# A change to a kernel

A Trainium2 kernel in Tile for eight cores. Each change is traced through the code before it is run; then its result is given, and at the end why.

## The inputs

From the reference program:

~~~python
D_MODEL = 1024
BATCH = 1
SEQ = 512
DEPTH = 2
GRID_W = 64
CTX_LEN = 256
HEAD_DIM = 64
A_HEADS = D_MODEL // 128
A_KV_HEADS = A_HEADS // 4
A_GROUP = A_HEADS // A_KV_HEADS
B_HEADS = D_MODEL // 256
B_VDIM = 2 * HEAD_DIM
A_WIDTH = A_HEADS * HEAD_DIM
B_WIDTH = B_HEADS * B_VDIM
D_MIX = A_WIDTH + B_WIDTH
A_Q = A_HEADS * HEAD_DIM
A_KV = A_KV_HEADS * HEAD_DIM
B_QK = B_HEADS * 2 * HEAD_DIM
B_V = B_HEADS * B_VDIM
COL_SIZES = (A_Q, A_KV, A_KV, B_QK, B_QK, B_V)
D_IN = sum(COL_SIZES)
D_FF = ((8 * D_MODEL // 3 + 127) // 128) * 128
CONV_W = 3
Q_BLOCK = 128
ROPE_THETA = 10000.0
EPS = 1e-6
kernel_name = "hybrid_gqa_diffattn_convffn_dit"
_drawn_inputs = setup_float32
def setup_float32(seed: int = 0) -> dict:
    key = jax.random.key(0)
    ks = jax.random.split(key, 24)
    f32 = jnp.float32
    nrm = lambda k, shape, s: jax.random.normal(k, shape, f32) * s
    return {
        "x": nrm(ks[0], (BATCH, SEQ, D_MODEL), 1.0),
        "c": nrm(ks[1], (BATCH, D_MODEL), 1.0),
        "ctx": nrm(ks[2], (BATCH, CTX_LEN, D_MODEL), 1.0),
        "c_ctx": nrm(ks[3], (D_MODEL,), 1.0),
        "w_ada": nrm(ks[4], (DEPTH, D_MODEL, 6 * D_MODEL), 0.3 * D_MODEL ** -0.5),
        "b_ada": nrm(ks[5], (DEPTH, 6 * D_MODEL), 0.02),
        "g_attn": 1.0 + nrm(ks[6], (DEPTH, D_MODEL), 0.02),
        "w_in": nrm(ks[7], (DEPTH, D_MODEL, D_IN), D_MODEL ** -0.5),
        "g_qa": 1.0 + nrm(ks[8], (DEPTH, HEAD_DIM), 0.02),
        "g_ka": 1.0 + nrm(ks[9], (DEPTH, HEAD_DIM), 0.02),
        "lam_q1": nrm(ks[10], (DEPTH, HEAD_DIM), 0.1),
        "lam_k1": nrm(ks[11], (DEPTH, HEAD_DIM), 0.1),
        "lam_q2": nrm(ks[12], (DEPTH, HEAD_DIM), 0.1),
        "lam_k2": nrm(ks[13], (DEPTH, HEAD_DIM), 0.1),
        "g_sub": 1.0 + nrm(ks[14], (DEPTH, B_VDIM), 0.02),
        "w_o": nrm(ks[15], (DEPTH, D_MIX, D_MODEL), D_MIX ** -0.5),
        "g_ffn": 1.0 + nrm(ks[16], (DEPTH, D_MODEL), 0.02),
        "w_up": nrm(ks[17], (DEPTH, D_MODEL, 2 * D_FF), D_MODEL ** -0.5),
        "conv_w": nrm(ks[18], (DEPTH, CONV_W, 2 * D_FF), CONV_W ** -0.5),
        "conv_b": nrm(ks[19], (DEPTH, 2 * D_FF), 0.02),
        "w_down": nrm(ks[20], (DEPTH, D_FF, D_MODEL), D_FF ** -0.5),
        "g_final": 1.0 + nrm(ks[21], (D_MODEL,), 0.02),
    }
def setup_float32(seed=0):
    import zlib
    import numpy as np
    out = dict(_drawn_inputs(seed))
    spreads = {}
    factors = {'g_attn': 8.0,
     'g_qa': 8.0,
     'g_ka': 8.0,
     'lam_q1': 8.0,
     'lam_k1': 8.0,
     'lam_q2': 4.483,
     'lam_k2': 3.747,
     'g_sub': 8.0,
     'g_ffn': 8.0,
     'conv_b': 8.0,
     'g_final': 2.742}
    for name, (base, spread) in spreads.items():
        noise = np.random.default_rng([zlib.crc32(name.encode()), seed]).standard_normal(out[name].shape)
        drawn = base * np.exp(spread * noise) if base else spread * noise
        out[name] = __import__('jax').numpy.asarray(drawn.astype(out[name].dtype))
    for name, factor in factors.items():
        out[name] = (out[name] * factor).astype(out[name].dtype)
    return out
def setup_inputs():
    return {k: jnp.asarray(v).astype(jnp.bfloat16) for k, v in setup_float32(0).items()}
~~~

## The kernel

This version passes the check below. Parts that the changes do not touch are left out, as marked.

~~~python
import math
import numpy as np
import ml_dtypes
from concourse import mybir
import concourse.bass as bass
BF = mybir.dt.bfloat16
F32 = mybir.dt.float32
HF = mybir.dt.float16
YS = 1.0 / 16
AF = mybir.ActivationFunctionType
ALU = mybir.AluOpType
AX = mybir.AxisListType
G = [list(range(8))]
EPS = 1e-6
D = 1024
NL, NCX = 512, 256
FF = 2816
FS = 352
CT = [(0, 128), (128, 128), (256, 96)]
def input_shard_spec():
    return {}
def _tables():
# ... lines 23 to 40 left out
    cb = np.concatenate([ident, blk, rt, sel.reshape(128, 256)], axis=1)
    rows = NL // 64
    row = np.repeat(np.arange(rows, dtype=np.float32), 64)
    col = np.tile(np.arange(64, dtype=np.float32), rows)
# ... lines 45 to 52 left out
def kernel(tc, ins, outs):
    nc = tc.nc
    out = outs[0]
    V, S, P = nc.vector, nc.scalar, nc.gpsimd
    strict, prev = [False], [None]
    class PE:
        def _do(self, f, a, k):
            i = f(*a, **k)
            if strict[0] and prev[0] is not None:
                tc.add_manual_dep(i.ins, prev[0].ins.name, mybir.DependencyInfo(
                    mybir.DependencyClass.NoSync, mybir.DependencyReason.DATA), reason="order")
            prev[0] = i
            return i
        def matmul(self, *a, **k):
            return self._do(nc.tensor.matmul, a, k)
        def transpose(self, *a, **k):
            return self._do(nc.tensor.transpose, a, k)
    T = PE()
# ... lines 71 to 83 left out
    with es:
# ... lines 85 to 87 left out
        def sb(name, shape, dt=BF):
            return pool.tile(shape, dt, name=name)
        def tmp(tag, shape, dt=BF, bufs=2):
            n = int(np.prod(shape[1:]))
            tg, full, nb = tag, shape, bufs
            if tag not in ("y", "ss", "pT", "aT", "dg", "dgb", "sm", "nm", "b0", "b8", "bv", "lk", "rl", "nr", "nrc", "nw"):
                if dt == F32:
                    tg, nb, w = "f", 6, 512
                elif n > 512:
                    tg, nb, w = "k", 6, 768
                else:
                    tg, nb, w = "h", 6, 512
                t = wk.tile([128, w], dt, name=tag, tag=tg, bufs=nb)
                v = t[0:shape[0], 0:n]
                if len(shape) == 3:
                    v = v.rearrange("p (a b) -> p a b", a=shape[1])
                return v
            if tag in ("lk", "bv"):
                nb = 1
            return wk.tile(shape, dt, name=tag, tag=tag, bufs=nb)
        bank = pp.tile([128, 8, 512], F32, name="bank")
        nxt = [0, None]
        pinned = set()
        def psum(shape, dt, nb):
            b = nxt[0]
            while b + nb > 8 or any(x in pinned for x in range(b, b + nb)):
                b = 0 if b + nb >= 8 else b + 1
            nxt[0] = (b + nb) % 8
            nxt[1] = set(range(b, b + nb))
            v = bank[0:shape[0], b:b + nb, :].rearrange("p b f -> p (b f)")
            if dt != F32:
                v = v.bitcast(dt)
            v = v[:, 0:int(np.prod(shape[1:]))]
            if len(shape) == 3:
                v = v.rearrange("p (a b) -> p a b", a=shape[1])
            return v
        def ps(shape=(128, 512), dt=F32):
            return psum(shape, dt, 1)
        def psb(shape, dt=F32):
            return psum(shape, dt, 2)
        e0 = sb("e0", [128, 8, 4], F32)
# ... lines 129 to 134 left out
        st_c = [sb(f"st_c{i}", [128, 8, 2], F32) for i in range(2)]
        hl0, hl1 = sb("hx", [128, 8, 512], HF), sb("hy", [128, 8, 512], HF)
        hc0, hc1 = sb("hxc", [128, 8, 256], HF), sb("hyc", [128, 8, 256], HF)
        h_l = [hl1, hl1, hl0]
        h_c = [hc1, hc1]
# ... lines 140 to 150 left out
        def pool_op(i):
            if trig[0] is not None:
                after(i, trig[0], sync=False)
            return i
        def ld(o, i, eng=None):
            return (eng or nc.sync).dma_start(out=o, in_=i)
        def after(x, y, sync=True):
            tc.add_manual_dep(x.ins, y.ins.name, mybir.DependencyInfo(
                mybir.DependencyClass.Sync if sync else mybir.DependencyClass.NoSync, mybir.DependencyReason.DATA), reason="order")
# ... lines 160 to 173 left out
        cb = sb("cb", [128, 640])
        late = []
        def ldx(t):
            return ld(xt[:, t, :], ins["x"][0, t * 128:(t + 1) * 128, :] if t < 4 else ins["ctx"][0, (t - 4) * 128:(t - 3) * 128, :])
# ... lines 178 to 240 left out
        def load_o(l):
            return [ld(wo[l][:], ins["w_o"][l, :, bass.ds(pid * 128, 128)].rearrange("(k p) f -> p k f", p=128))]
        def load_u(l):
            return [ld(wu[l][:, k2 * 4:k2 * 4 + 4, gv, :],
                       ins["w_up"][l, k2 * 512:(k2 + 1) * 512, bass.ds(pid * FS + gv * FF, FS)].rearrange("(k p) f -> p k f", p=128))
                    for gv in range(2) for k2 in range(2)]
        def load_d(l):
            return [ld(wd[l][0:w, i, :], ins["w_down"][l, bass.ds(pid * FS + o, w), :]) for i, (o, w) in enumerate(CT)]
# ... lines 249 to 269 left out
        after(act_last, first_tbl, sync=False)
        silv = sil[:].rearrange("p (t k) -> p t k", t=2)
        def nl_tables(behind):
            i = nc.scalar.preload_act_table_set("natural_log_exp_and_others")
            after(i, behind, sync=False)
        nl_tables(act_last)
        def silu_tables(behind):
            i = nc.scalar.preload_act_table_set("silu_and_others")
            after(i, behind, sync=False)
        def warm(n):
            p_ = ps()
            for _ in range(n):
                T.matmul(p_[:], ident, cb[:, 0:512], start=True, stop=True)
        def bcast(dst, src, **kw):
            s = sems.pop(0)
            dst, src = (x if isinstance(x, bass.AP) else x[:] for x in (dst, src))
            n = cc.remote_dma_broadcast_einops(dst, src, remote_sem=s, **kw)
            cc.wait_inc(s, n, acquire=[dst])
            trig[0] = cc.last_trigger
        def ag(dst, src):
            n = len((src if isinstance(src, bass.AP) else src[:]).shape)
            ax = " ".join("abcd"[:n - 1])
            return bcast(dst, src, repeat=f"R p {ax} -> S p R {ax}")
        def ada(w, nj, dst, nm):
            p = ps([128, nj * 2])
            for j in range(nj):
                for k in range(8):
                    T.matmul(p[:, j * 2:j * 2 + 2], w[:, k, j * 128:(j + 1) * 128], silv[:, :, k], start=(k == 0), stop=(k == 7))
            s = sb(nm, [128, nj * 2], F32)
            ev = V.tensor_copy(s[:], p[:])
            ag(dst, s)
            return ev
        ev0 = ada(wa0, 2, e0, "se0")
        for i_ in late:
            after(i_, ev0)
        pr = ps([128, 16], BF)
# ... lines 306 to 312 left out
        mod = sb("mod", [128, 96, 2], F32)
        def mod_in(buf, lo, n):
            V.tensor_tensor(mod[:, lo:lo + n, :], buf[:].rearrange("p r (j t) -> p (r j) t", t=2),
                            bT[:, lo:lo + n].unsqueeze(2).broadcast_to([128, n, 2]), ALU.add)
        mod_in(e0, 0, 16)
        gsc0 = sb("gsc0", [128, 8, 2], F32)
        V.scalar_tensor_tensor(gsc0[:], mod[:, 8:16, :], 1.0, cola[:, 0:8].unsqueeze(2).broadcast_to([128, 8, 2]), ALU.add, ALU.mult)
        shb = [[None, None], [None, None]]
        def mk_sh(l, v, nm):
            t = sb(nm, [128, 8, 2], HF)
            V.tensor_copy(t[:], mod[:, l * 48 + v * 8:l * 48 + v * 8 + 8, :])
            return t
# ... lines 325 to 328 left out
        for t in range(6):
            j = tmp("junkf", [128, 512], F32).bitcast(BF)
            if t % 2 == 0:
                S.activation(j, xt[:, t, :], AF.Square, accum_out=ssq[:, t:t + 1])
            else:
                V.scalar_tensor_tensor(j, xt[:, t, :], 1.0, xt[:, t, :], ALU.mult, ALU.mult, accum_out=ssq[:, t:t + 1])
                r_ = slice(t - 1, t + 1)
                rl = tmp("rl", [128, 2], F32)
                S.activation(rl[:, 0:2], ssq[:, r_], AF.Ln, scale=1.0 / D, bias=eps_ap)
                S.activation(rs0[:, r_], rl[:, 0:2], AF.Exp, scale=-0.5)
                for t_ in (t - 1, t):
                    V.tensor_scalar(xnt[t_ // 2][:, t_ % 2, :], xt[:, t_, :], rs0[:, t_:t_ + 1], None, ALU.mult)
        ld(wa2, ins["w_ada"][1, :, bass.ds(pid * 768, 768)].rearrange("(k p) f -> p k f", p=128))
        load_o(1)
        for nh in range(2):
            ld(gfin[nh * 32:nh * 32 + 32, :], ins["g_final"][nh * 512:nh * 512 + 512].partition_broadcast(32))
        pts = [psb([128, 2, 1024], HF) for _ in range(3)]
        def x_tr(p_, c, t):
            T.transpose(p_[:, c % 2, t * 128:(t + 1) * 128], xnt[t // 2][:, t % 2, c * 128:(c + 1) * 128], identh[:])
        def x_ev(p_, c):
            if c % 8 in (1, 4, 7):
                S.activation(hl0[:, c, :], p_[:, c % 2, 0:512], AF.Identity, scale=gsc0[:, c, 0:1])
                S.activation(hc0[:, c, :], p_[:, c % 2, 512:768], AF.Identity, scale=gsc0[:, c, 1:2])
            else:
                V.tensor_scalar(hl0[:, c, :], p_[:, c % 2, 0:512], gsc0[:, c, 0:1], None, ALU.mult)
                V.tensor_scalar(hc0[:, c, :], p_[:, c % 2, 512:768], gsc0[:, c, 1:2], None, ALU.mult)
# ... lines 355 to 357 left out
        for c in range(6):
            x_ev(pts[c // 2], c)
        pts.append(psb([128, 2, 1024], HF))
        for t in range(6):
            for c in (6, 7):
# ... lines 363 to 372 left out
        def rope_tabs(l):
            m_ = {}
            for nm, src, col in (("rk", rt, 2 + l), ("dk", ident, 2 + l), ("rq", rt, l), ("dq", ident, l)):
                m_[nm] = sb(f"{nm}{l}", [128, 128], HF)
                pool_op(P.tensor_scalar(m_[nm][:], src, colq[:, col:col + 1], None, ALU.mult))
            rtabs.append(m_)
        rth = sb("rth", [128, 128], HF)
        V.tensor_copy(rth[:], rt)
        rope_tabs(0)
        kTt = {a: sb("kT" + a, [128, 768], HF) for a in "ab"}
        qTt = {a: sb("qT" + a, [128, 384], HF) for a in "ab"}
        alt = sb("al", [128, 2, 256], HF)
        act = sb("act", [128, 3, 768])
        sdl = xbig[:, 0:4, :].rearrange("p a (b f) -> p (a b) f", b=2)
        sdc = xbig[:, 4:6, :].rearrange("p a (b f) -> p (a b) f", b=4)
        vAB = sb("vAB", [128, 6, 192], HF)
        def qkv_pre(l, behind=None):
            W = win[l]
            sh = shb[l][0]
            names = ["ak", "bk", "aq", "bq"]
            pb0 = ps([128, 8])
            for i in (1, 3, 0, 2):
                n = names[i]
                for k in range(8):
                    T.matmul(pb0[:, i * 2:i * 2 + 2], W[n][:, k, :], sh[:, k, :], start=(k == 0), stop=(k == 7))
            b0 = tmp("b0", [128, 4, 2], F32)
            ev = V.tensor_copy(b0[:].rearrange("p a t -> p (a t)"), pb0[:])
            if behind:
                after(ev, behind(), sync=False)
            b8 = tmp("b8", [128, 2], F32)
            V.tensor_scalar(b8[:], b0[:, 3, :], 0.125, None, ALU.mult)
            return b0, b8
        def qkv(l, hl, hc, hook=None, pre=None):
            last = l == 1
            W = win[l]
            sh = shb[l][0]
            b0, b8 = pre if pre else qkv_pre(l)
            kbs, rb = {}, {}
            def norms(sq, n, nm, pm=None):
                pm = psb([128, 768]) if pm is None else pm
                for lo in range(0, n, 512):
                    hi = min(n, lo + 512)
                    T.matmul(pm[:, lo:hi], blk, sq[:, lo:hi], start=True, stop=True)
                lk = tmp(nm, [128, n], F32)
                S.activation(lk[:, 0:n], pm[:, 0:n], AF.Ln, bias=eps_ap)
                S.activation(lk[:, 0:n], lk[:, 0:n], AF.Exp, scale=-0.5)
                return lk
            def rope_b():
                pk, kb = pkb[0], kbs["b"]
                prots = [ps([128, 512]), ps([128, 256])]
                for (lo, n, bi, co, si, dst) in ((0, 512, 1, cs[:, 0, 0:512], cs[:, 1, 0:512], kTt["b"]), (512, 256, 3, cs[:, 0, 512:768], cs[:, 1, 512:768], qTt["b"])):
                    prot = prots.pop(0)
                    T.matmul(prot[:], rth[:], kb[:, lo:lo + n], start=True, stop=True)
                    t1 = tmp("t1", [128, 512], F32)
                    t2 = tmp("t2", [128, 512], F32)
                    V.scalar_tensor_tensor(t1[:, 0:n], pk[:, lo:lo + n], b0[:, bi, 0:1], co, ALU.add, ALU.mult)
                    V.tensor_tensor(t2[:, 0:n], prot[:], si, ALU.mult)
                    V.tensor_tensor(dst[:, 0:n], t1[:, 0:n], t2[:, 0:n], ALU.add)
            pkb = []
            def rope_v(a):
                kc, ks = tmp("kc", [128, 768], HF), tmp("ks", [128, 768], HF)
                V.tensor_tensor(kc[:], kbs[a][:], cs[:, 0], ALU.mult)
                V.tensor_tensor(ks[:], kbs[a][:], cs[:, 1], ALU.mult)
                rb[a] = kc, ks
            def rope_p(a, lk=None):
                kc, ks = rb[a]
                pr_ = psb([128, 768])
                m_ = rtabs[l]
                for lo, hi, r_, d_ in ((0, 512, "rk", "dk"), (512, 768, "rq", "dq")):
                    r_, d_ = (m_[r_][:], m_[d_][:]) if a == "a" else (rth[:], identh[:])
                    T.matmul(pr_[:, lo:hi], d_, kc[:, lo:hi], start=True, stop=False)
                    T.matmul(pr_[:, lo:hi], r_, ks[:, lo:hi], start=False, stop=True)
                if a == "a":
                    V.tensor_tensor(kTt[a][:, 0:512], pr_[:, 0:512], lk[:, 0:512], ALU.mult)
                    V.tensor_tensor(qTt[a][:, 0:256], pr_[:, 512:768], lk[:, 512:768], ALU.mult)
                else:
                    S.activation(kTt[a][:, 0:512], pr_[:, 0:512], AF.Copy)
                    S.activation(qTt[a][:, 0:256], pr_[:, 512:768], AF.Copy)
            for a in "ba":
                i = 0 if a == "a" else 1
                if a == "a" and last:
                    hook("mid")
                pk = psb([128, 768])
                if a == "b":
                    pkb.append(pk)
                pinned.update(nxt[1])
                if a == "a":
                    pin_ = pin_ | nxt[1]
                else:
                    pin_ = set(nxt[1])
                for k in range(8):
                    T.matmul(pk[:, 0:512], W[a + "k"][:, k, :], hl[:, k, :], start=(k == 0), stop=(k == 7))
                    if a == "a" and last and k == 4:
                        hook("mid2")
                if a == "a":
                    rope_b()
                    pinned.difference_update(pin_)
                for k in range(8):
                    T.matmul(pk[:, 512:768], W[a + "q"][:, k, :], hl[:, k, bass.ds(half_pe * 256, 256)], start=(k == 0), stop=(k == 7))
                kb = kbs[a] = tmp("kb", [128, 768], HF)
                S.activation(kb[:, 0:512], pk[:, 0:512], AF.Identity, bias=b0[:, i, 0:1])
                S.activation(kb[:, 512:768], pk[:, 512:768], AF.Identity, bias=b0[:, i + 2, 0:1])
                if a == "a":
                    sq = tmp("sqk", [128, 768])
                    S.activation(sq[:, 0:512], pk[:, 0:512], AF.Square, bias=b0[:, 0, 0:1])
                    S.activation(sq[:, 512:768], pk[:, 512:768], AF.Square, bias=b0[:, 2, 0:1])
                if a == "a":
                    rope_v(a)
            m = 256 if last else 384
            def ctx_part(a):
                i = 0 if a == "a" else 1
                pc = ps([128, 384])
                for k in range(8):
                    T.matmul(pc[:, 0:256], W[a + "k"][:, k, :], hc[:, k, :], start=(k == 0), stop=(k == 7))
                if not last:
                    for k in range(8):
                        T.matmul(pc[:, 256:384], W[a + "q"][:, k, :], hc[:, k, bass.ds(half_pe * 128, 128)], start=(k == 0), stop=(k == 7))
                if a == "b":
                    S.activation(kTt[a][:, 512:768], pc[:, 0:256], AF.Identity, bias=b0[:, 1, 1:2])
                    if not last:
                        S.activation(qTt[a][:, 256:384], pc[:, 256:384], AF.Identity, bias=b8[:, 1:2], scale=0.125)
                else:
                    cb_ = tmp("kcb", [128, 384], HF)
                    sc_ = tmp("sqc", [128, 384])
                    S.activation(sc_[:, 0:256], pc[:, 0:256], AF.Square, bias=b0[:, 0, 1:2])
                    V.tensor_scalar(cb_[:, 0:256], pc[:, 0:256], b0[:, 0, 1:2], colq[:, 2 + l:3 + l], ALU.add, ALU.mult)
                    if not last:
                        S.activation(sc_[:, 256:384], pc[:, 256:384], AF.Square, bias=b0[:, 2, 1:2])
                        V.tensor_scalar(cb_[:, 256:384], pc[:, 256:384], b0[:, 2, 1:2], gq8[:, l:l + 1], ALU.add, ALU.mult)
                    def fin_():
                        lc = norms(sc_, m, "lq", pc if last else ps([128, m]))
                        V.tensor_tensor(kTt[a][:, 512:768], cb_[:, 0:256], lc[:, 0:256], ALU.mult)
                        if not last:
                            V.tensor_tensor(qTt[a][:, 256:384], cb_[:, 256:384], lc[:, 256:384], ALU.mult)
                    return fin_
            def vbias():
                bv = tmp("bv", [128, 2, 192], F32)
                pbv = ps([128, 2, 192])
                for t in range(2):
                    for k in range(8):
                        T.matmul(pbv[:, t, :], sh[:, k, t:t + 1].broadcast_to([128, 128]), W["v"][:, k, :], start=(k == 0), stop=(k == 7))
                V.tensor_copy(bv[:], pbv[:])
                return bv
            def values(ts):
                for t in ts:
                    pv = ps([128, 2, 192])
                    for j in range(2):
                        tt = t + j
                        for k in range(8):
                            lhs = hl[:, k, tt * 128:(tt + 1) * 128] if tt < 4 else hc[:, k, (tt - 4) * 128:(tt - 3) * 128]
                            T.matmul(pv[:, j, :], lhs, W["v"][:, k, :], start=(k == 0), stop=(k == 7))
                    V.tensor_tensor(vAB[:, t:t + 2, :], pv[:], bvt[0][:, 0 if t < 4 else 1, :].unsqueeze(1).broadcast_to([128, 2, 192]), ALU.add)
            bvt = []
            if last:
                rope_p("a", norms(sq, 768, "lk"))
                nxt[0] = 4
                bvt.append(vbias())
                values([0])
                nxt[0] = 0
                hook("ctx")
                nxt[0] = 4
                values([2])
                nxt[0] = 6
                ctx_part("b")
                fin_ = ctx_part("a")
                hb = attend_S(l, "b", 0, 2, 0, None, [0])
                fin_()
                hb = attend_S(l, "b", 0, 2, 0, hb, [1])
                nxt[0] = 0
                ha = attend_S(l, "a", 0, 2, 0, None, [0])
                ha = attend_S(l, "a", 0, 2, 0, ha, [1])
                aTb = attend_T(l, "b", hb, [0], 0, None, True)
                values([4])
                nxt[0] = 4
                attend_T(l, "b", hb, [1], 0, aTb, True)
                nxt[0] = 0
                aTa = attend_T(l, "a", ha, [0], 0)
            else:
                ctx_part("b")
                hook("lam")
                hb = attend_S(l, "b", 0, 2, 0, None, [0])
                rope_p("a", norms(sq, 768, "lk"))
                fin_ = ctx_part("a")
                hb = attend_S(l, "b", 0, 2, 0, hb, [1])
                hook(0)
                fin_()
                bvt.append(vbias())
                ha = attend_S(l, "a", 0, 2, 0, None, [0])
                values([0])
                aTb = attend_T(l, "b", hb, [0], 0)
                values([2])
                ha = attend_S(l, "a", 0, 2, 0, ha, [1])
                values([4])
                attend_T(l, "b", hb, [1], 0, aTb)
                aTa = attend_T(l, "a", ha, [0], 0)
                hook(1)
            pb_ = attend_P(l, "b", aTb, 2, 0, alt, True)
            attend_T(l, "a", ha, [1], 0, aTa)
            pb_()
            attend_P(l, "a", aTa, 2, 0, alt)
            ag(ra_l[l], alt)
        force = []
        last_exp, last_al = [None], [None]
        def attend_S(l, a, q0, nqt, k0, st=None, qts=None):
            kn = 768 - k0
            if st is None:
                st = {}, {}, tmp("sm", [128, 4], F32, 4), tmp("nm", [128, 4], F32, 4)
            pt, dg, sm, nm = st
            for qt in (range(nqt) if qts is None else qts):
                pss = [psb([128, kn]) for _ in range(2)]
                for lo in range(0, kn, 512):
                    hi = min(kn, lo + 512)
                    for j in range(2):
                        r = slice(j * 64, j * 64 + 64)
                        mm = T.matmul(pss[j][:, lo:hi], qTt[a][r, q0 + qt * 128:q0 + (qt + 1) * 128], kTt[a][r, k0 + lo:k0 + hi], start=True, stop=True)
                        if force:
                            after(mm, force.pop(), sync=False)
                for j in range(2):
                    x = qt * 2 + j
                    V.reduce_max(nm[:, x:x + 1], pss[j][:], axis=AX.X, negate=True)
                    pt[j, qt] = tmp("pT", [128, 768], HF, 8)
                    last_exp[0] = S.activation(pt[j, qt][:, 0:kn], pss[j][:], AF.Exp, bias=nm[:, x:x + 1], accum_out=sm[:, x:x + 1])
                V.reciprocal(sm[:, qt * 2:qt * 2 + 2], sm[:, qt * 2:qt * 2 + 2])
                for j in range(2):
                    x = qt * 2 + j
                    if a == "b" and j == 1:
                        dg[j, qt] = tmp("dgb", [128, 128], BF, 2)
                        (P if nqt == 2 else V).tensor_scalar(dg[j, qt][:], ident, sm[:, x:x + 1], nlam[:, l:l + 1], ALU.mult, ALU.mult)
                    else:
                        dg[j, qt] = tmp("dg", [128, 128], HF, 6)
                        (V if a == "a" or nqt == 1 else P).tensor_scalar(dg[j, qt][:], ident, sm[:, x:x + 1], None, ALU.mult)
            return st
        def attend_O(l, a, ptdg, q0, nqt, k0, dst):
            attend_P(l, a, attend_T(l, a, ptdg, range(nqt), k0), nqt, k0, dst)
        def attend_T(l, a, ptdg, qts, k0, aT=None, ev=False):
            pt, dg = ptdg[0:2]
            nk = 6 - k0 // 128
            if aT is None:
                aT = {j: tmp("aT", [128, 6, 256], HF if a == "a" else BF, 3) for j in range(2 if a == "a" else 1)}
            for qt in qts:
                for j in aT:
                    p_ = psb([128, nk, 128])
                    for i in range(nk):
                        c = i * 128
                        if a == "a":
                            T.matmul(p_[:, i, :], pt[j, qt][:, c:c + 128], dg[j, qt][:], start=True, stop=True)
                        else:
                            T.matmul(p_[:, i, :], pt[0, qt][:, c:c + 128], dg[0, qt][:], start=True, stop=False)
                            T.matmul(p_[:, i, :], pt[1, qt][:, c:c + 128], dg[1, qt][:], start=False, stop=True)
                    o_ = aT[j][:, 0:nk, qt * 128:(qt + 1) * 128]
                    if j == 1 or ev:
                        V.tensor_copy(o_, p_[:])
                    else:
                        S.activation(o_, p_[:], AF.Copy)
            return aT
        def attend_P(l, a, aT, nqt, k0, dst, split=False):
            qn = nqt * 128
            kts = list(range(k0 // 128, 6))
            nk = len(kts)
            if a == "a":
                po = ps([128, qn])
                for j in range(2):
                    for i, kt in enumerate(kts):
                        T.matmul(po[j * 64:(j + 1) * 64, :], vAB[:, kt, 0:64], aT[j][:, i, 0:qn], start=(i == 0), stop=(i == nk - 1))
                S.activation(dst[:, 0, :], po[:], AF.Copy)
            else:
                po = ps([128, qn])
                pin_ = nxt[1]
                for i, kt in enumerate(kts):
                    T.matmul(po[:], vAB[:, kt, 64:192], aT[0][:, i, 0:qn], start=(i == 0), stop=(i == nk - 1))
                sq = tmp("sqd", [128, 256])
                S.activation(sq[:, 0:qn], po[:], AF.Square)
                pm = ps([128, qn])
                if split:
                    pin_ = nxt[1] | pin_
                    pinned.update(pin_)
                def tail():
                    if split:
                        pinned.difference_update(pin_)
                    T.matmul(pm[:], o128[:], sq[:, 0:qn], start=True, stop=True)
                    rs = tmp("rsd", [128, 256], F32)
                    S.activation(rs[:, 0:qn], pm[:], AF.Ln, bias=eps_ap)
                    last_exp[0] = S.activation(rs[:, 0:qn], rs[:, 0:qn], AF.Exp, scale=-0.5)
                    last_al[0] = V.scalar_tensor_tensor(dst[:, 1, :], po[:], gsub[:, l:l + 1], rs[:, 0:qn], ALU.mult, ALU.mult)
                if split:
                    return tail
                tail()
        def wo_proj(l, buf, o, n, t):
            ph = [ps([128, 256]) for _ in range(n // 256)]
            for lo in range(0, n, 256):
                for c in range(8):
                    h, ab = c % 4, c // 4
                    w_ = 2 if n == 256 else 1
                    r0 = 2 * h + lo // 256
                    T.matmul(ph[lo // 256][:], wo[l][:, c, :], buf[:, r0:r0 + w_, ab, :], start=(c == 0), stop=(c == 7))
                V.scalar_tensor_tensor(xres[:, o + lo:o + lo + 256], ph[lo // 256][:], own[l][:, 2, t:t + 1], xres[:, o + lo:o + lo + 256], ALU.mult, ALU.add)
        def send_y(o, n, scale, hdst, sdst, nm):
            sq = tmp("sqy", [128, 512])
            y = tmp("y", [128, n], HF)
            for lo in range(0, n, 256):
                S.activation(sq[:, lo:lo + 256], xres[:, o + lo:o + lo + 256], AF.Square)
                V.tensor_scalar(y[:, lo:lo + 256], xres[:, o + lo:o + lo + 256], scale, None, ALU.mult)
            return lambda: send_b(n, sq, y, hdst, sdst)
        def send_b(n, sq, y, hdst, sdst):
            m = n // 128
            p_ = ps([128, m])
            for t in range(m):
                T.matmul(p_[:, t:t + 1], sq[:, t * 128:(t + 1) * 128], ones[:, 0:1], start=True, stop=True)
            s_ = tmp("ss", [128, m], F32)
            V.tensor_copy(s_[:], p_[:])
            ag(sdst, s_)
            ag(hdst, y)
        I32 = mybir.dt.int32
        def rsqrt_ms(o, ss, p, m):
            x, y, a = (tmp("nw", [128, 4], F32, 6) for _ in range(3))
            x, y, a = x[0:p, 0:m], y[0:p, 0:m], a[0:p, 0:m]
            V.tensor_scalar(x, ss, 1.0 / D, EPS, ALU.mult, ALU.add)
            V.tensor_scalar(y.bitcast(I32), x.bitcast(I32), 1, None, ALU.logical_shift_right)
            V.tensor_scalar(y.bitcast(I32), y.bitcast(I32), -1, 0x5F3759DF, ALU.mult, ALU.add)
            for it in range(3):
                V.tensor_tensor(a, y, y, ALU.mult)
                V.scalar_tensor_tensor(a, a, -0.5, x, ALU.mult, ALU.mult)
                V.scalar_tensor_tensor(o if it == 2 else y, a, 1.5, y, ALU.add, ALU.mult)
        nr_op, nrc_op = [None], [None]
        def norm_in(hb, st, n, newton=False, behind=(), staged=False):
            m = n // 128
            r_ = tmp("nr", [128, 4], F32)
            f_ = V.tensor_reduce(r_[:, 0:m], st[:].rearrange("p r t -> p t r"), axis=AX.X, op=ALU.add)
            rc_ = tmp("nrc", [128, 4], HF)
            if newton:
                rs_ = tmp("nr", [128, 4], F32)
                rsqrt_ms(rs_[:, 0:m], r_[:, 0:m], 128, m)
                V.tensor_scalar(rc_[:, 0:m], rs_[:, 0:m], 1.0 / YS, None, ALU.mult)
            else:
                S.activation(r_[:, 0:m], r_[:, 0:m], AF.Ln, scale=1.0 / D, bias=eps_ap)
                nrc_op[0] = S.activation(rc_[:, 0:m], r_[:, 0:m], AF.Exp, scale=-0.5, bias=epst[:, 1:2])
            nr_op[0] = f_
            def stage_b():
                p_ = ps([128, n])
                for t in range(m):
                    mm = T.matmul(p_[:, t * 128:(t + 1) * 128], rc_[:, t:t + 1].broadcast_to([128, 128]), identh[:], start=True, stop=True)
                    if t == 0 and behind:
                        after(mm, behind[0], sync=False)
                        if len(behind) > 1:
                            after(f_, behind[1], sync=False)
                rb_ = tmp("nrb", [128, 512], HF)
                last_exp[0] = S.activation(rb_[:, 0:n], p_[:], AF.Copy)
                def stage_c():
                    for k in range(8):
                        i_ = V.tensor_tensor(hb[:, k, :], hb[:, k, :], rb_[:, 0:n], ALU.mult)
                    return i_
                return stage_c
            return stage_b if staged else stage_b()()
# ... lines 726 to 739 left out
        def ffn_bias_b(l, pb0, bf, fx):
            for i, (o, w) in enumerate(CT):
                pv_ = pb0[0:w, i * 4:i * 4 + 4].rearrange("p (g t) -> p g t", g=2)
                cvv = cv[0:w, i, l * 8:l * 8 + 8].rearrange("p (g k) -> p g k", g=2)
                f_ = V.tensor_tensor(bf[0:w, i], pv_, wsum[0:w, i, l * 2:l * 2 + 2].unsqueeze(2).broadcast_to([w, 2, 2]), ALU.mult)
                if l == 1:
                    after(f_, last_al[0], sync=False)
                V.tensor_tensor(bf[0:w, i], bf[0:w, i], cvv[:, :, 3:4].broadcast_to([w, 2, 2]), ALU.add)
                for e, tap in enumerate((0, 2)):
                    V.scalar_tensor_tensor(fx[0:w, i, :, :, e], pv_, -1.0, cvv[:, :, tap:tap + 1].broadcast_to([w, 2, 2]), ALU.mult, ALU.mult)
            return bf, fx
        def up(l, src, n, t, c0, bf, fx, tiles=(0, 1, 2), mid=None):
            for i in tiles:
                o, w = CT[i]
# ... lines 754 to 776 left out
        last_act = [None]
        def down(l, c0, n, sd, rbuf, mid=None, pre=None):
            pgs = {}
            def part(c, ts):
                pg = pgs.setdefault(c, None) or psb([128, 2, 512])
                pgs[c] = pg
                for cc_ in range(2):
                    for i in ts:
                        o, w = CT[i]
                        md = T.matmul(pg[:, cc_, 0:n], wd[l][0:w, i, (c + cc_) * 128:(c + cc_ + 1) * 128], act[0:w, i, c0:c0 + n], start=(i == 0), stop=(i == 2))
                return pg, md
# ... lines 788 to 802 left out
        def reduce_in(l, c0, n, rbuf, t):
            ph = [ps([128, 256]) for _ in range(n // 256)]
            for lo in range(0, n, 256):
                for r_ in range(8):
                    T.matmul(ph[lo // 256][:], ident, rbuf[:, r_, lo:lo + 256], start=(r_ == 0), stop=(r_ == 7))
                x_ = xres[:, c0 + lo:c0 + lo + 256]
                V.scalar_tensor_tensor(x_, ph[lo // 256][:], own[l][:, 5, t:t + 1], x_, ALU.mult, ALU.add)
# ... lines 810 to 816 left out
        def late_mod(l):
            o = sb(f"own{l}", [128, 6, 2], F32)
            V.tensor_copy(o[:], modv[:, l, :, bass.ds(pid_v, 1), :].squeeze(2))
            gw = sb(f"gown{l}", [128, 2], F32)
            V.tensor_copy(gw[:, 0:1], cola[:, bass.ds(pid_v + 8 * l, 1)])
            V.tensor_copy(gw[:, 1:2], colf[:, bass.ds(pid_v + 8 * l, 1)])
            g_ = sb(f"gsc{l}_", [128, 2, 2], F32)
            for i, v in enumerate((1, 4)):
                V.tensor_scalar(g_[:, i, :], o[:, v, :], 1.0, gw[:, i:i + 1], ALU.add, ALU.mult)
            V.tensor_scalar(g_[:], g_[:], YS, None, ALU.mult)
            own.append(o)
            gsc.append(g_)
        xres = sb("xres", [128, 768], F32)
        nlam, gsub = sb("nlam", [128, 2], F32), sb("gsub", [128, 2], F32)
        def lambdas():
            lam = sb("lam", [128, 2, 2], F32)
            lprod = tmp("lprod", [128, 512], F32)[:, 0:256].rearrange("p (a l d) -> p a l d", a=2, l=2)
            lmv = lamv[:].rearrange("p (a b) l d -> p a b l d", b=2)
            V.tensor_tensor(lprod, lmv[:, :, 0], lmv[:, :, 1], ALU.mult)
            V.reduce_sum(lam[:], lprod, axis=AX.X)
            S.activation(lam[:], lam[:], AF.Exp)
            lam_init = [0.8 - 0.6 * math.exp(-0.3 * l) for l in range(2)]
            V.tensor_tensor(nlam[:], lam[:, 1, :], lam[:, 0, :], ALU.subtract)
            for l in range(2):
                V.tensor_scalar(nlam[:, l:l + 1], nlam[:, l:l + 1], -lam_init[l], None, ALU.add)
                V.tensor_scalar(gsub[:, l:l + 1], colf[:, 16 + l:17 + l], 1.0 - lam_init[l], None, ALU.mult)
        def hook0(step):
            if step == "lam":
                return lambdas()
            if step == 0:
                ada(wa1, 4, e1, "se1")
                load_d(1)
                return
            p = psb([128, 768], BF)
            for t in range(6):
                T.transpose(p[:, t * 128:(t + 1) * 128], xo[:, t, :], ident)
            S.activation(xres[:], p[:], AF.Copy)
            ada(wa2, 6, e2, "se2")
            rope_tabs(1)
        strict[0], prev[0] = True, None
        qkv(0, hl0, hc0, hook0)
        mod_in(e1, 16, 32)
        shb[0][1] = mk_sh(0, 3, "sh01")
        late_mod(0)
        ac = sb("ac", [128, 2, 128], HF)
        hb = attend_S(0, "b", 256, 1, 512)
        warm(5)
        cv = sb("cv", [128, 3, 16], F32)
        wsum = sb("wsum", [128, 3, 4], F32)
        for i, (o, w) in enumerate(CT):
# ... lines 867 to 869 left out
            cvv = cv[0:w, i, :].rearrange("p (g k) -> p g k", k=4)
            V.tensor_reduce(wsum[0:w, i, :], cvv[:, :, 0:3], axis=AX.X, op=ALU.add)
        bf0, fx0 = ffn_bias(0)()
        warm(4)
# ... lines 874 to 876 left out
        warm(4)
        aTb = attend_T(0, "b", hb, [0], 512)
        ha = attend_S(0, "a", 256, 1, 512)
        with hp():
            sy()
        warm(3)
        aTa = attend_T(0, "a", ha, [0], 512)
        attend_P(0, "b", aTb, 1, 512, ac)
        attend_P(0, "a", aTa, 1, 512, ac)
        ag(ra_c, ac)
        warm(6)
        with hp():
            g1 = norm_in(h_l[0], st_l[0], 512)
            silu_tables(last_exp[0])
        for i_ in load_win(1):
            after(i_, g1)
        warm(3)
        up(0, h_l[0], 512, 0, 0, bf0, fx0, (0,))
        wo_proj(0, ra_c, 512, 256, 1)
        sy = send_y(512, 256, gsc[0][:, 1, 1:2], h_c[0], st_c[0], "c0")
        sl = up(0, h_l[0], 512, 0, 0, bf0, fx0, (1, 2), sy)
        for i_ in load_u(1):
            after(i_, sl)
        mod_in(e2, 48, 48)
        shb[1][0] = mk_sh(1, 0, "sh10")
        shb[1][1] = mk_sh(1, 3, "sh11")
        late_mod(1)
        down(0, 0, 512, sdl, rd_l, lambda md: norm_in(h_c[0], st_c[0], 256, True, (md, last_act[0])))
        up(0, h_c[0], 256, 1, 512, bf0, fx0, (0, 1))
        with hp():
            reduce_in(0, 0, 512, rd_l, 0)
            sy = send_y(0, 512, gsc[1][:, 0, 0:1], h_l[1], st_l[1], "l1")
        sl = up(0, h_c[0], 256, 1, 512, bf0, fx0, (2,))
        with hp():
            sy()
        nl_tables(sl)
        fb1 = [ffn_bias(1)]
        nst = []
        down(0, 512, 256, sdc, rd_c, None, lambda: nst.append(norm_in(h_l[1], st_l[1], 512, staged=True)))
        nmul = nst[0]()
        pre1 = qkv_pre(1, nmul)
        syc = []
        def hook1(step):
            if step == "mid":
                with hp():
                    reduce_in(0, 512, 256, rd_c, 1)
                    syc.append(send_y(512, 256, gsc[1][:, 0, 1:2], h_c[1], st_c[1], "c1"))
            elif step == "mid2":
                with hp():
                    syc[0]()
            elif step == "ctx":
                with hp():
                    return norm_in(h_c[1], st_c[1], 256)
        qkv(1, h_l[1], h_c[1], hook1, pre1)
        def gate_wd():
            g2r = wa0[:, 4:8, :].bitcast(HF).rearrange("p (h a) (b f) -> p h (a b) f", h=2, b=2)
            for hh in range(2):
                p_ = ps([128, 4, 128])
                for c in range(4):
                    dgt = tmp("dgt", [128, 128], HF)
                    f_ = V.tensor_scalar(dgt[:], ident, mod[:, 48 + 40 + hh * 4 + c, 0:1], None, ALU.mult)
                    after(f_, last_al[0], sync=False)
                    T.matmul(p_[:, c, :], ones[:], dgt[:], start=True, stop=True)
                S.activation(g2r[:, hh], p_[:], AF.Copy)
            return g2r
        def gate_b(g2r):
            wdg = wd[1].bitcast(HF)
            for i, (o, w) in enumerate(CT):
                pool_op(P.tensor_tensor(wdg[0:w, i, :], wd[1][0:w, i, :], g2r[0:w].rearrange("p a b c -> p (a b c)"), ALU.mult))
            return wdg
        g2r_ = gate_wd()
        bf1, fx1 = fb1[0]()
        warm(8)
        with hp():
            wo_proj(1, ra_l[1], 0, 512, 0)
            send_y(0, 512, gsc[1][:, 1, 0:1], h_l[2], st_l[2], "l2")()
            xs = sb("xs", [128, 8, 64])
            V.tensor_copy(xs[:].rearrange("p s (u a) -> p s u a", u=4), xres[:, 0:512].rearrange("p (u s a) -> p s u a", u=4, s=8))
            bcast(rrx, xs, rearrange="R p S f -> S p R f")
            wdg = gate_b(g2r_)
            warm(6)
            norm_in(h_l[2], st_l[2], 512)
            silu_tables(last_exp[0])
        warm(3)
        nl_tables(up(1, h_l[2], 512, 0, 0, bf1, fx1))
        sfv = wu[0][:].rearrange("p k g f -> p (k g f)")
        fin = []
        nxt[0] = (nxt[0] + nxt[0] % 2) % 8
        for q in range(2):
            p_ = ps([64, 512])
            pinned.update(nxt[1])
            for r_ in range(8):
                T.matmul(p_[r_ // 4 * 32:r_ // 4 * 32 + 32, r_ % 4 * 128:r_ % 4 * 128 + 128], rrx[:, r_, q * 32:q * 32 + 32], ident, start=(r_ % 4 == 0), stop=False)
            fin.append(p_)
        sds, pgs = [], {}
        def fpart(q, u, ts):
            if (q, u) not in pgs:
                pgs[q, u] = psb([128, 2, 512])
            pg = pgs[q, u]
            tk = slice((q * 2 + u) * 128, (q * 2 + u + 1) * 128)
            for i in ts:
                w = CT[i][1]
                for nh in range(2):
                    T.matmul(pg[:, nh, :], act[0:w, i, tk], wdg[0:w, i, nh * 512:(nh + 1) * 512], start=(i == 0), stop=(i == 2))
            return pg
# ... lines 982 to 984 left out
        for n_, (q, u) in enumerate(order):
            pg = fpart(q, u, (2,) if n_ < 3 else (0, 1, 2))
            if u == 0:
                sds.append(sfv[:, q * 2048:(q + 1) * 2048].rearrange("p (u f) -> p u f", u=2))
                S.activation(sds[q][:, 0, :], pg[:].rearrange("p a f -> p (a f)"), AF.Copy)
            else:
                V.tensor_copy(sds[q][:, 1, :], pg[:].rearrange("p a f -> p (a f)"))
# ... lines 992 to 996 left out
        for q in range(2):
            p_ = fin[q]
            for u in range(2):
                for nh in range(2):
                    T.matmul(p_[nh * 32:nh * 32 + 32, :], selv[:, u, 0:32], rf[q][:, u, nh * 512:nh * 512 + 512], start=False, stop=(u == 1))
            j = tmp("fj", [64, 512], F32)
            S.activation(j[:], p_[:], AF.Square, accum_out=fss[:, q:q + 1])
            pt_ = ps([64, 1])
            T.matmul(pt_[:], pair[:], fss[:, q:q + 1], start=True, stop=True)
            S.activation(fss[:, 2 + q:3 + q], pt_[:], AF.Ln, scale=1.0 / D, bias=epst[0:64, 0:1])
            S.activation(fss[:, 2 + q:3 + q], fss[:, 2 + q:3 + q], AF.Exp, scale=-0.5)
            V.scalar_tensor_tensor(fo[:, q, :], p_[:], fss[:, 2 + q:3 + q], gfin[:], ALU.mult, ALU.mult)
            ag(ro[q], fo[:, q, :])
# ... lines 1010 to 1013 left out
~~~

## The check

Each version is built for the chip and then run in the instruction-level simulator with its race detector on. The run must end, and the outputs must be finite and agree with the reference within bounds. A version can fail by a data race, a semaphore race, a deadlock, NaN or inf, wrong values, a read of memory that it has not written, or a refusal by the build. The simulator fills memory that was never written with NaN and refuses most reads of bytes that still belong to an earlier tile. Tile gives a tile its slot at its first write; tiles of one tag take their slots in the order in which the code first writes them, while other ready work may be reordered; a deadlock over slots is found when the kernel is built. The race detector takes semaphore waits and drains, with what follows from them, as order. Queue order serves between TensorE's matmuls and transposes, except in the row-tile case below; on another engine it does not order a compute instruction's write after an earlier compute instruction's read, whatever the distance. It also counts as data races, when nothing orders them, two engines on one PSUM bank and 32-partition quadrant, reads included; two matmuls from different row tiles of one tiling mode into one bank and quadrant; and two Pool instructions in which different Q7 cores both read or both write the same 16 partitions, the cores being counted from each operand's start partition. A wait on an engine's compute instruction covers its earlier compute instructions. Most reads of SBUF or PSUM bytes last written under another tensor's name are refused, padding included.

## Change 1, to the kernel above

~~~diff
--- before.py
+++ after.py
@@ -408,13 +408,15 @@
             sh = shb[l][0]
             b0, b8 = pre if pre else qkv_pre(l)
             kbs, rb = {}, {}
-            def norms(sq, n, nm, pm=None):
+            def norms(sq, n, nm, pm=None, cb=None):
                 pm = psb([128, 768]) if pm is None else pm
                 for lo in range(0, n, 512):
                     hi = min(n, lo + 512)
                     T.matmul(pm[:, lo:hi], blk, sq[:, lo:hi], start=True, stop=True)
                 lk = tmp(nm, [128, n], F32)
                 S.activation(lk[:, 0:n], pm[:, 0:n], AF.Ln, bias=eps_ap)
+                if cb:
+                    cb()
                 S.activation(lk[:, 0:n], lk[:, 0:n], AF.Exp, scale=-0.5)
                 return lk
             def rope_b():
@@ -434,7 +436,7 @@
                 V.tensor_tensor(kc[:], kbs[a][:], cs[:, 0], ALU.mult)
                 V.tensor_tensor(ks[:], kbs[a][:], cs[:, 1], ALU.mult)
                 rb[a] = kc, ks
-            def rope_p(a, lk=None):
+            def rope_p(a, lk=None, mid=None):
                 kc, ks = rb[a]
                 pr_ = psb([128, 768])
                 m_ = rtabs[l]
@@ -442,6 +444,8 @@
                     r_, d_ = (m_[r_][:], m_[d_][:]) if a == "a" else (rth[:], identh[:])
                     T.matmul(pr_[:, lo:hi], d_, kc[:, lo:hi], start=True, stop=False)
                     T.matmul(pr_[:, lo:hi], r_, ks[:, lo:hi], start=False, stop=True)
+                if mid:
+                    mid()
                 if a == "a":
                     V.tensor_tensor(kTt[a][:, 0:512], pr_[:, 0:512], lk[:, 0:512], ALU.mult)
                     V.tensor_tensor(qTt[a][:, 0:256], pr_[:, 512:768], lk[:, 512:768], ALU.mult)
@@ -505,15 +509,23 @@
                         if not last:
                             V.tensor_tensor(qTt[a][:, 256:384], cb_[:, 256:384], lc[:, 256:384], ALU.mult)
                     return fin_
-            def vbias():
+            def vbias_t(pbv, t):
+                for k in range(8):
+                    T.matmul(pbv[:, t, :], sh[:, k, t:t + 1].broadcast_to([128, 128]), W["v"][:, k, :], start=(k == 0), stop=(k == 7))
+            def vbias(ts=(0, 1)):
                 bv = tmp("bv", [128, 2, 192], F32)
                 pbv = ps([128, 2, 192])
-                for t in range(2):
-                    for k in range(8):
-                        T.matmul(pbv[:, t, :], sh[:, k, t:t + 1].broadcast_to([128, 128]), W["v"][:, k, :], start=(k == 0), stop=(k == 7))
-                V.tensor_copy(bv[:], pbv[:])
-                return bv
-            def values(ts):
+                vbias_t(pbv, 0)
+                if last:
+                    yield
+                vbias_t(pbv, 1)
+                bvt.append(bv)
+                if last:
+                    S.activation(bv[:], pbv[:], AF.Copy)
+                else:
+                    V.tensor_copy(bv[:], pbv[:])
+                yield
+            def values(ts, late=False):
                 for t in ts:
                     pv = ps([128, 2, 192])
                     for j in range(2):
@@ -521,32 +533,54 @@
                         for k in range(8):
                             lhs = hl[:, k, tt * 128:(tt + 1) * 128] if tt < 4 else hc[:, k, (tt - 4) * 128:(tt - 3) * 128]
                             T.matmul(pv[:, j, :], lhs, W["v"][:, k, :], start=(k == 0), stop=(k == 7))
-                    V.tensor_tensor(vAB[:, t:t + 2, :], pv[:], bvt[0][:, 0 if t < 4 else 1, :].unsqueeze(1).broadcast_to([128, 2, 192]), ALU.add)
+                    def ev():
+                        V.tensor_tensor(vAB[:, t:t + 2, :], pv[:], bvt[0][:, 0 if t < 4 else 1, :].unsqueeze(1).broadcast_to([128, 2, 192]), ALU.add)
+                    if late:
+                        return ev
+                    ev()
             bvt = []
             if last:
-                rope_p("a", norms(sq, 768, "lk"))
+                nst, nmul = [], []
                 nxt[0] = 4
-                bvt.append(vbias())
-                values([0])
+                vb = vbias()
+                next(vb)
                 nxt[0] = 0
-                hook("ctx")
+                lk_ = norms(sq, 768, "lk", None, lambda: nst.append(hook("ctx")))
+                next(vb)
+                nxt[0] = 6
+                def nrb_():
+                    nxt[0] = 5
+                    nmul.append(nst[0]())
+                rope_p("a", lk_, nrb_)
+                nxt[0] = 3
+                v0 = values([0], True)
+                nmul[0]()
+                v0()
                 nxt[0] = 4
-                values([2])
-                nxt[0] = 6
                 ctx_part("b")
                 fin_ = ctx_part("a")
+                nxt[0] = 0
                 hb = attend_S(l, "b", 0, 2, 0, None, [0])
                 fin_()
+                nxt[0] = 6
+                v2 = values([2], True)
+                nxt[0] = 3
                 hb = attend_S(l, "b", 0, 2, 0, hb, [1])
+                v2()
+                nxt[0] = 7
+                v4 = values([4], True)
                 nxt[0] = 0
                 ha = attend_S(l, "a", 0, 2, 0, None, [0])
+                v4()
+                nxt[0] = 3
                 ha = attend_S(l, "a", 0, 2, 0, ha, [1])
+                nxt[0] = 6
                 aTb = attend_T(l, "b", hb, [0], 0, None, True)
-                values([4])
+                nxt[0] = 0
+                attend_T(l, "b", hb, [1], 0, aTb, True)
+                nxt[0] = 6
+                aTa = attend_T(l, "a", ha, [0], 0)
                 nxt[0] = 4
-                attend_T(l, "b", hb, [1], 0, aTb, True)
-                nxt[0] = 0
-                aTa = attend_T(l, "a", ha, [0], 0)
             else:
                 ctx_part("b")
                 hook("lam")
@@ -556,7 +590,7 @@
                 hb = attend_S(l, "b", 0, 2, 0, hb, [1])
                 hook(0)
                 fin_()
-                bvt.append(vbias())
+                next(vbias())
                 ha = attend_S(l, "a", 0, 2, 0, None, [0])
                 values([0])
                 aTb = attend_T(l, "b", hb, [0], 0)
@@ -579,19 +613,20 @@
                 st = {}, {}, tmp("sm", [128, 4], F32, 4), tmp("nm", [128, 4], F32, 4)
             pt, dg, sm, nm = st
             for qt in (range(nqt) if qts is None else qts):
-                pss = [psb([128, kn]) for _ in range(2)]
-                for lo in range(0, kn, 512):
-                    hi = min(kn, lo + 512)
+                pss = psum([128, 2, kn], F32, 3 if kn == 768 else 1)
+                cuts = (((0, 512), (512, 768)), ((0, 256), (256, 768))) if kn == 768 else (((0, kn),),) * 2
+                for p_ in range(len(cuts[0])):
                     for j in range(2):
+                        lo, hi = cuts[j][p_]
                         r = slice(j * 64, j * 64 + 64)
-                        mm = T.matmul(pss[j][:, lo:hi], qTt[a][r, q0 + qt * 128:q0 + (qt + 1) * 128], kTt[a][r, k0 + lo:k0 + hi], start=True, stop=True)
+                        mm = T.matmul(pss[:, j, lo:hi], qTt[a][r, q0 + qt * 128:q0 + (qt + 1) * 128], kTt[a][r, k0 + lo:k0 + hi], start=True, stop=True)
                         if force:
                             after(mm, force.pop(), sync=False)
                 for j in range(2):
                     x = qt * 2 + j
-                    V.reduce_max(nm[:, x:x + 1], pss[j][:], axis=AX.X, negate=True)
+                    V.reduce_max(nm[:, x:x + 1], pss[:, j, :], axis=AX.X, negate=True)
                     pt[j, qt] = tmp("pT", [128, 768], HF, 8)
-                    last_exp[0] = S.activation(pt[j, qt][:, 0:kn], pss[j][:], AF.Exp, bias=nm[:, x:x + 1], accum_out=sm[:, x:x + 1])
+                    last_exp[0] = S.activation(pt[j, qt][:, 0:kn], pss[:, j, :], AF.Exp, bias=nm[:, x:x + 1], accum_out=sm[:, x:x + 1])
                 V.reciprocal(sm[:, qt * 2:qt * 2 + 2], sm[:, qt * 2:qt * 2 + 2])
                 for j in range(2):
                     x = qt * 2 + j
@@ -926,7 +961,7 @@
                     syc[0]()
             elif step == "ctx":
                 with hp():
-                    return norm_in(h_c[1], st_c[1], 256)
+                    return norm_in(h_c[1], st_c[1], 256, staged=True)
         qkv(1, h_l[1], h_c[1], hook1, pre1)
         def gate_wd():
             g2r = wa0[:, 4:8, :].bitcast(HF).rearrange("p (h a) (b f) -> p h (a b) f", h=2, b=2)
~~~

### Trace

1. The hunks, in the diff's order.
   - `norms` gains `cb=None`, called between the Ln and the Exp on tag `lk` or `lq`.
   - `rope_p` gains `mid`, called after its four matmuls and before the two evictions.
   - `vbias` becomes a generator with helper `vbias_t`. It uses one PSUM bank and tag `bv`, and in the last layer the eviction moves from V to S.
   - `values` gains `late`, which returns the eviction as a closure.
   - The `if last:` sequence is reordered with new `nxt[0]` settings, and the else branch uses `next(vbias())`.
   - `attend_S` replaces two `psb` regions of two banks each with one `psum([128, 2, kn], F32, 3 if kn == 768 else 1)`. Its matmul cuts and order change, and the readers index `pss[:, j, ...]`.
   - `hook1("ctx")` now returns a staged `norm_in`.

2. `norms` and its hook. Does the parameter `cb` hide the constant tile `cb`? The body reads `blk`, `sq`, `pm` and `eps_ap` only, so the shadowing is harmless. When called, `hook("ctx")` runs `norm_in(..., staged=True)`, which emits a V reduce and S Ln/Exp on tags `nr` and `nrc`, then returns `stage_b` without taking PSUM. `nst.append` stores that callable.

3. The generator. For layer 0, `next(vbias())` runs both `vbias_t` calls, skips the first yield because `last` is false, appends `bv`, copies it and stops at the final yield. All instructions are emitted. In the last layer the first `next(vb)` emits t=0 into bank 4. The second emits t=1, appends and copies with S, which may read PSUM and write SBUF. `bvt[0]` exists before `v0()` runs. Tag `bv` has one slot and each layer writes it once, so no slot cycle appears here.

4. Last-layer banks by hand.
   - `nxt=4`: `pbv` takes bank 4.
   - `nxt=0`: `pm` takes 0–1.
   - `nxt=6`: `pr_` takes 6–7; `mid` sets 5, and `stage_b` takes bank 5.
   - `nxt=3`: `values([0])` takes 3.
   - `nxt=4`: `ctx_part("b")` takes 4 and `ctx_part("a")` takes 5.
   - `nxt=0`: the first scores take 0–2. `fin_()` reuses `pc`, bank 5, whose values were already read into `sc_` and `cb_`.
   - `values([2])` takes 6, and the next scores 3–5.
   - `values([4])` takes 7, then scores 0–2 and 3–5.
   - `attend_T` takes 6–7, then 0–1, then 6–7 and 0–1.

   Is a live result overwritten by name? Bank 4's `pbv` is copied before `ctx_part("b")` writes there, and each later reuse comes after the emitted reads. The bank numbers are consistent.

5. Does the deferred multiply reach `hc` before its use? `nmul[0]()` emits eight V multiplies on `h_c[1]`, and `ctx_part("b")` follows. `values([0])` and `values([2])` read `hl`; `values([4])` reads `hc` later. `late` returns on its first trip, and each call passes a one-element list, so `t` and `pv` are the intended ones.

6. The score view with kn = 768. `psum` gives `[128, 1536]`, then `[128, 2, 768]`. Head j=0 occupies fp32 columns 0–767 and j=1 occupies 768–1535. With start bank b:
   - j=0, 0:512 fills bank b.
   - j=1, 0:256 gives columns 768–1023, the upper half of bank b+1.
   - j=0, 512:768 gives columns 512–767, the lower half of bank b+1.
   - j=1, 256:768 gives columns 1024–1535, bank b+2.

   Does a matmul straddle a bank? None does, so the one-bank limit holds. The cuts appear chosen for that.

7. Are the `start=True` flags harmful in the shared bank? The Trainium skill's PSUM page says `first_mm` clears bits and not data over the bank's quadrants. Each of these matmuls is a complete group with start and stop, so neither loses its sum. Numerically, in queue order, the values stand.

8. Are the two matmuls into bank b+1 ordered? The operands are `qTt[a][r, ...]` and `kTt[a][r, ...]` with `r = slice(j * 64, j * 64 + 64)`. For j=0 the contraction uses partitions 0–63, array rows 0–63. For j=1 it uses 64–127, the other row tile of the same 64-row mode. Both write 128 output partitions, so all four quadrants of bank b+1. The emission order for the first trip in layer 0 is j=0 cut 0, j=1 cut 0 (bank b+1, row tile 64), j=0 cut 1 (bank b+1, row tile 0), j=1 cut 1. The second and third are adjacent on the queue.

9. Could something separate them? `T` adds only `DependencyClass.NoSync` edges, and `force` likewise passes `sync=False`. No V, S or Pool instruction sits between them, so no semaphore wait can carry the completion of one to the other. Tile gives two TensorE instructions queue order only, and that does not serve across these two row tiles in one bank and quadrant. The PSUM page says that such writes from different row tiles into one bank and quadrant raise a collision, or silently give wrong sums at one or two columns. Disjoint columns do not help, since the rule is by bank and quadrant. Before the change, each j had its own two banks, so the pair never met. This is a conflict on every call with kn = 768.

10. The kn = 256 calls, `attend_S(0, "b", 256, 1, 512)` and the `"a"` one, now take one bank. `cuts` is `((0, 256),)` for both heads, so j=0 writes columns 0–255 and j=1 writes 256–511 of the same bank, back to back from row tiles 0 and 64. The same fault recurs there even more plainly.

11. The readers. V's `reduce_max` for j=1 touches banks b+1 and b+2 while S's Exp for j=0 touches b and b+1. Could these collide? Tile serialises same-bank pairs on two engines within a tensor, and `bank` is one tensor, so this costs time only.

12. Could a build refusal come first? Shapes, engines and PSUM widths fit: `nb=3` satisfies the search loop in `psum`, and `S.activation(..., AF.Copy)` is a form already used. No new tags or growing SBUF tiles appear. The left-out parts of `down` and `ffn_bias` do not bear on the score matmuls.

13. Weighing. The control flow, the bank map and the values close. What remains is the shared middle bank at kn = 768 and the shared single bank at kn = 256, written by neighbouring matmuls from different row tiles with no wait between. It is met in the first `attend_S` of layer 0 and does not depend on scheduling luck, because strict order keeps the pair adjacent. The forecast is a data race report on PSUM.

Verdict before the run: it fails with a data race (chance of passing: 4 in 100).

### Result

The version failed with a data race.

~~~text
concourse.bass_interp.WorkerRaceCondition: Worker process crashed during simulation: 1 (exit code 1), 2 (exit code 1), 3 (exit code 1), 4 (exit code 1), 5 (exit code 1), 6 (exit code 1), 7 (exit code 1), 8 (exit code 1)
Worker 1 raised bass_rust.PsumBankConflict: PSUM bank conflict (core 0): PE WRITE(bank_109) and the earlier PE WRITE(bank_109) both use PSUM bank 1, partitions 0-31, and nothing orders them: the earlier instruction is PE instruction #306 and engine PE is only synchronized with PE instructions through #302. PSUM collision: two Tensor Engine matmuls from different row tiles (stationary operands at SBUF partitions 64 and 0, tiling mode 64x128) write the same PSUM bank quadrant (partitions 0-127 and 0-127) without ordering. The PE array runs different row tiles of one tiling mode concurrently; on  [cut]
Prior Instruction I-500 :  PE Matmult out=[dt.float32@bank_109_set+768:[[4096, 128], [1, 256]]] in=[dt.float16@kTb_364_set+49152:[[768, 64], [1, 256]], dt.float16@qTb_366_set+24576:[[384, 64], [1, 128]]] start_tensor_calc=True stop_tensor_calc=True tile_size=(64, 128) tile_position=(64, 0) ldweights=False  update:S[PE_88]+=2 layer=timed_kernel
Current Instruction I-501 :  PE Matmult wait:S[Activation_88]>=23 out=[dt.float32@bank_109_set+512:[[4096, 128], [1, 256]]] in=[dt.float16@kTb_364_set+512:[[768, 64], [1, 256]], dt.float16@qTb_366_set:[[384, 64], [1, 128]]] start_tensor_calc=True stop_tensor_calc=True tile_size=(64, 128) tile_position=(0, 0) ldweights=False  update:S[PE_88]++1 layer=timed_kernel
Prior Instruction Traceback:
File "kernel.py", line 892, in kernel
qkv(0, hl0, hc0, hook0)
File "kernel.py", line 587, in qkv
hb = attend_S(l, "b", 0, 2, 0, None, [0])
File "kernel.py", line 622, in attend_S
mm = T.matmul(pss[:, j, lo:hi], qTt[a][r
~~~

## Trying a fix

Step 8 found this fault: prior I-500 is head 1, cut `0:256`, at position (64, 0), columns 768 on; current I-501 is head 0, cut `512:768`, at (0, 0), columns 512 on. Both write bank 1, and PE is synchronized only through #302, short of #306. Step 10 names the kn = 256 twin. Reading head 0's maximum between the two writes supplies the missing wait.

~~~diff
--- before.py
+++ after.py
@@ -615,15 +615,20 @@
             for qt in (range(nqt) if qts is None else qts):
                 pss = psum([128, 2, kn], F32, 3 if kn == 768 else 1)
-                cuts = (((0, 512), (512, 768)), ((0, 256), (256, 768))) if kn == 768 else (((0, kn),),) * 2
-                for p_ in range(len(cuts[0])):
-                    for j in range(2):
-                        lo, hi = cuts[j][p_]
-                        r = slice(j * 64, j * 64 + 64)
-                        mm = T.matmul(pss[:, j, lo:hi], qTt[a][r, q0 + qt * 128:q0 + (qt + 1) * 128], kTt[a][r, k0 + lo:k0 + hi], start=True, stop=True)
-                        if force:
-                            after(mm, force.pop(), sync=False)
+                def score(j, lo, hi):
+                    r = slice(j * 64, j * 64 + 64)
+                    mm = T.matmul(pss[:, j, lo:hi], qTt[a][r, q0 + qt * 128:q0 + (qt + 1) * 128], kTt[a][r, k0 + lo:k0 + hi], start=True, stop=True)
+                    if force:
+                        after(mm, force.pop(), sync=False)
+                def top(j):
+                    x = qt * 2 + j
+                    V.reduce_max(nm[:, x:x + 1], pss[:, j, :], axis=AX.X, negate=True)
+                for j, lo, hi in ((0, 0, 512), (1, 256, 768), (0, 512, 768)) if kn == 768 else ((0, 0, kn),):
+                    score(j, lo, hi)
+                top(0)
+                score(1, 0, 256)
                 for j in range(2):
                     x = qt * 2 + j
-                    V.reduce_max(nm[:, x:x + 1], pss[:, j, :], axis=AX.X, negate=True)
+                    if j == 1:
+                        top(1)
                     pt[j, qt] = tmp("pT", [128, 768], HF, 8)
                     last_exp[0] = S.activation(pt[j, qt][:, 0:kn], pss[:, j, :], AF.Exp, bias=nm[:, x:x + 1], accum_out=sm[:, x:x + 1])
~~~

Head 0's maximum reads the shared bank after head 0's matmul, and head 1's write there must wait for that Vector read, so semaphores order the row tiles at both widths. The other cuts use separate banks, all columns are still written once, and no slot or bank is added. The new order has no circular wait. The risks are bank tracking over disjoint columns and a hidden second fault in the rearranged last layer; a pass is more likely. Chance of passing: 80 in 100.

The patched version passed the check.

The run confirms that the patched order passes at kn = 768 and at kn = 256; it was not run on a chip. The patch cures the fault: a Vector read now stands between the writes of the two row tiles. Given up is the overlap of the heads' matmuls in the shared bank, and at kn = 256 the overlap of both whole matmuls. The three-bank layout and the new last-layer schedule stay.

## Why change 1 failed

The deciding rule is in the check and in the message: TensorE queue order does not serve between writes from different row tiles of one tiling mode into one bank and quadrant. The PSUM page of the Trainium skill adds that software must synchronize such writes. Before the change, each head's own two banks protected these lines.

The pairing is a fault on the chip too: that page gives a measured error 1004 at four or more fp32 columns per matmul. This kernel's case there is not run.

The trace in hindsight. Step 8 decided it: the message's pair is its second and third matmuls.

Step 13's "with no wait between" is false: I-501 carries a wait, on an Activation semaphore. Step 9's narrower claim, that no wait carries the completion of one to the other, holds.

The failing run settles the conflict at kn = 768. Step 10's second fault, at kn = 256, was not reached by it; by the code it is the same pairing in one bank. The patched version puts head 0's maximum between the writes at both widths.

To carry over. When score buffers of two heads are packed tighter in PSUM, list the bank and the row tile of every matmul: writes from different row tiles of one tiling mode into one bank and quadrant need a wait that covers the earlier one, or an explicit drain between them, even on disjoint columns.
